# A change to a kernel

A Trainium2 kernel in Tile. Each change is traced through the code before it is run; then its result is given, and at the end why.

## The inputs

From the reference program:

~~~python
D_MODEL = 1024
BATCH = 1
SEQ = 256
DEPTH = 1
MEM_LEN = 256
CHUNK = 64
ML_HEADS = 4
ML_DV = D_MODEL // ML_HEADS
ML_DQK = ML_DV // 2
ML_QK_W = ML_HEADS * ML_DQK
ML_V_W = ML_HEADS * ML_DV
GDN_DK = 128
GDN_DV = 128
GDN_QK_HEADS = D_MODEL // GDN_DK
GDN_V_HEADS = 2 * GDN_QK_HEADS
GDN_QK_W = GDN_QK_HEADS * GDN_DK
GDN_V_W = GDN_V_HEADS * GDN_DV
GDN_CONV_CH = 2 * GDN_QK_W + GDN_V_W
CONV_K = 4
XA_HEADS = 4
XA_DH = D_MODEL // XA_HEADS
N_EXPERTS = 32
TOP_K = 4
D_EXPERT = D_MODEL
SWIGLU_LIMIT = 7.0
SWIGLU_ALPHA = 1.702
MOE_BLOCK = 256
DN_ALPHA = (2 * DEPTH) ** 0.25
DN_BETA = (8 * DEPTH) ** -0.25
LN_EPS = 1e-5
RMS_EPS = 1e-6
IN_SPLITS = (ML_QK_W, ML_QK_W, ML_V_W, ML_V_W, 2 * ML_HEADS,
             GDN_CONV_CH, GDN_V_W, GDN_V_HEADS, GDN_V_HEADS, D_MODEL, D_MODEL)
IN_W = sum(IN_SPLITS)
kernel_name = 'hybrid_mlstm_gdn_xattn_moe_deepnorm'
~~~

The reference program's inputs, by name, type and shape:

~~~text
x: float32 [1, 256, 1024]
mem: float32 [1, 256, 1024]
ln_in_g: float32 [1024]
ln_in_b: float32 [1024]
w_in: float32 [1, 1024, 11304]
ml_gate_bias: float32 [1, 8]
ml_norm_g: float32 [1, 1024]
gdn_conv_w: float32 [1, 4, 4096]
gdn_a_log: float32 [1, 16]
gdn_dt_bias: float32 [1, 16]
gdn_norm_g: float32 [1, 128]
w_branch_ml: float32 [1, 1024, 1024]
w_branch_gdn: float32 [1, 2048, 1024]
w_mix_out: float32 [1, 1024, 1024]
ln1_g: float32 [1, 1024]
ln1_b: float32 [1, 1024]
xa_wq: float32 [1, 1024, 1024]
xa_wk: float32 [1, 1024, 1024]
xa_wv: float32 [1, 1024, 1024]
xa_wo: float32 [1, 1024, 1024]
ln2_g: float32 [1, 1024]
ln2_b: float32 [1, 1024]
w_router: float32 [1, 1024, 32]
b_router: float32 [1, 32]
w_gu: float32 [1, 32, 1024, 2048]
b_gu: float32 [1, 32, 2048]
w_dn: float32 [1, 32, 1024, 1024]
b_dn: float32 [1, 32, 1024]
ln3_g: float32 [1, 1024]
ln3_b: float32 [1, 1024]
~~~

## The kernel

This version passes the check below. Parts that the changes do not touch are left out, as marked.

~~~python
from contextlib import ExitStack
import concourse.bass as bass
import concourse.tile as tile
from concourse import mybir
from concourse._compat import with_exitstack
F32 = mybir.dt.float32
F32R = mybir.dt.float32r
BF16 = mybir.dt.bfloat16
I32 = mybir.dt.int32
U32 = mybir.dt.uint32
AF = mybir.ActivationFunctionType
OP = mybir.AluOpType
AX = mybir.AxisListType
PSUM = bass.MemoryType.PSUM
DRAM = bass.MemoryType.DRAM
S = 256
D = 1024
KT = 8
CH = 64
NCH = S // CH
HQ = 8
HV = 16
MH = 4
NE = 32
CAP = 64
ALPHA = 2.0 ** 0.25
NEG = -1.0e30
RING = 20
ORD = "vmvvmvvmvvmvmmmm"
JY = 2
FILL = ["", "", "0", "gu", ""]
IY = 5
LN1Y = 1
GM_PRE = 3
R0 = 2
LY = 2
RY1 = 1
RY2 = 2
RY3 = 2
LK = 1
MQ0, MK0, MV0, MO0, MIF0 = 0, 512, 1024, 2048, 3072
CV0, GZ0, GA0, GM0, GG0 = 3080, 7176, 9224, 9256, 10280
class Block:
    def __init__(self, w2d, r0, c0, x, tm=False, first=True, last=True, evac=None, before=None, after=None):
        self.w2d, self.r0, self.c0, self.x, self.tm = w2d, r0, c0, x, tm
        self.first, self.last, self.evac, self.before, self.after = first, last, evac, before, after
        self.ps, self.half_evac = None, None
@with_exitstack
def tile_layer(ctx: ExitStack, tc: tile.TileContext, A, out, stop=None):
    nc = tc.nc
    x2 = A["x"][0]
    mem2 = A["mem"][0]
    w_in = A["w_in"][0]
    ctx.enter_context(tc.manual_schedule())
    const = ctx.enter_context(tc.tile_pool(name="const", bufs=1))
    keep = ctx.enter_context(tc.tile_pool(name="keep", bufs=1))
    dram = ctx.enter_context(tc.tile_pool(name="dram", bufs=1, space=DRAM))
    pctx = ctx.enter_context(ExitStack())
    psum = pctx.enter_context(tc.tile_pool(name="psum", bufs=1, space=PSUM))
    sm = ctx.enter_context(tc.tile_pool(name="small", bufs=2))
    rctx = ctx.enter_context(ExitStack())
    wpool = rctx.enter_context(tc.tile_pool(name="wpool", bufs=1, side="right"))
    act1 = rctx.enter_context(tc.tile_pool(name="act1", bufs=6, side="right"))
    tmp = rctx.enter_context(tc.tile_pool(name="tmp", bufs=9, side="right"))
    lctx = ctx.enter_context(ExitStack())
    act2 = lctx.enter_context(tc.tile_pool(name="act2", bufs=9))
    mk_pool = lctx.enter_context(tc.tile_pool(name="mix_small", bufs=1))
    def ps_proj(name):
        return psum.tile([128, 512], F32, name=name, tag="pp", bufs=3)
    def ps_misc(name):
        return psum.tile([128, 512], F32, name=name, tag="pt", bufs=5)
    def a1(shape, dt, name):
        return act1.tile(shape, dt, name=name, tag="a1")
    def a2(shape, dt, name):
        return act2.tile(shape, dt, name=name, tag="a2")
    def t2(shape, name, dt=F32):
        return tmp.tile(shape, dt, name=name, tag="t2")
    def bcast_row(dst, ap1d):
        nc.gpsimd.dma_start(dst, bass.AP(tensor=ap1d.tensor, offset=ap1d.offset, ap=[[0, 128], [1, D]]))
    def dump(t):
        nc.sync.dma_start(out[0].rearrange("(t p) d -> p t d", p=128), t)
    blocks = []
    sides = []
    def load(b, by_cols=False):
        b.raw = wpool.tile([128, KT, 256], F32, name="w_raw", tag="w_raw", bufs=2)
        b.hi, b.lo = [], []
        for c in range(2 if by_cols else 0):
            cs = slice(c * 128, (c + 1) * 128)
            nc.sync.dma_start(b.raw[:, :, cs],
                              b.w2d[b.r0:b.r0 + D, b.c0 + c * 128:b.c0 + (c + 1) * 128].rearrange("(k p) c -> p k c", p=128))
        for kh in range(0 if by_cols else 2):
            r0 = b.r0 + kh * 512
            nc.sync.dma_start(b.raw[:, 4 * kh:4 * kh + 4],
                              b.w2d[r0:r0 + 512, b.c0:b.c0 + 256].rearrange("(k p) c -> p k c", p=128))
    def split_part(b, c):
        if b.tm:
            shape, raw = [128, 4, 256], b.raw[:, 4 * c:4 * c + 4]
        else:
            shape, raw = [128, KT, 128], b.raw[:, :, c * 128:(c + 1) * 128]
        sp = wpool.tile([128, 2] + shape[1:], F32R, name="w_sp", tag="w_sp", bufs=4)
        hi, lo = sp[:, 0], sp[:, 1]
        nc.scalar.copy(hi, raw)
        nc.vector.tensor_sub(lo, raw, hi)
        b.hi.append(hi)
        b.lo.append(lo)
# ... lines 106 to 126 left out
    def step_sides():
        for g in list(sides):
            try:
                next(g)
            except StopIteration:
                sides.remove(g)
    def drain(g):
        if g in sides:
            for _ in g:
                pass
            sides.remove(g)
    def spawn(g):
        sides.append(g)
        try:
            next(g)
        except StopIteration:
            sides.remove(g)
        return g
    def run_blocks(seq, ahead=()):
        full = list(seq) + list(ahead)
        def get(i):
            return full[i] if i < len(full) else None
# ... lines 149 to 175 left out
    def evac_now(gen):
        for _ in gen:
            pass
    ident = const.tile([128, 128], F32, name="ident")
    imj = const.tile([128, 128], F32, name="imj")
    nc.gpsimd.iota(imj, pattern=[[1, 128]], base=0, channel_multiplier=-1, allow_small_or_imprecise_dtypes=True)
    nc.vector.tensor_scalar(ident, imj, 0.0, None, op0=OP.is_equal)
    ones = const.tile([128, 128], F32, name="ones")
    nc.vector.memset(ones, 1.0)
    eps_ln = const.tile([128, 1], F32, name="eps_ln")
    nc.vector.memset(eps_ln, 1e-5)
    eps_rms = const.tile([128, 1], F32, name="eps_rms")
# ... lines 188 to 192 left out
    hres = keep.tile([128, 2, D], F32, name="hres")
    def affine_col(dst, src, g, b, on_act):
        if on_act:
            nc.scalar.activation(dst, src, AF.Identity, bias=b, scale=g)
        else:
            nc.vector.tensor_scalar(dst, src, g, b, op0=OP.mult, op1=OP.add)
    def transpose_split(src, hi, lo, gb=None):
        for kp in range(KT // 2):
            ps = ps_misc("ps_tr").rearrange("p (k t) -> p k t", k=2)
            for t in range(2):
                for k in range(2):
                    nc.tensor.transpose(ps[:, k, t * 128:(t + 1) * 128],
                                        src[:, t, (2 * kp + k) * 128:(2 * kp + k + 1) * 128], ident)
            h = ps
            if gb is not None:
                h = t2([128, 2, S], "hT")
                for k in range(2):
                    c = 2 * kp + k
# ... lines 211 to 214 left out
    def gen_affine(gb, g, b, n):
        bcast_row(gb[:, 0], g)
        bcast_row(gb[:, 1], b)
        for _ in range(n):
            yield
        for t in range(2):
            yield
            nc.vector.tensor_mul(hres[:, t], hres[:, t], gb[:, 0])
            yield
            nc.vector.tensor_add(hres[:, t], hres[:, t], gb[:, 1])
    def small_params():
        P = {}
        P["smif"] = mk_pool.tile([128, KT, 8], F32, name="smif")
        P["sgab"] = mk_pool.tile([128, KT, 32], F32, name="sgab")
        nc.gpsimd.dma_start(P["smif"], w_in[:, MIF0:MIF0 + 8].rearrange("(k p) c -> p k c", p=128))
        nc.gpsimd.dma_start(P["sgab"], w_in[:, GA0:GA0 + 32].rearrange("(k p) c -> p k c", p=128))
        P["gb_r"] = t2([16, 128], "gb_r")
        for i, nm in enumerate(("ln_in_g", "ln_in_b")):
            nc.gpsimd.dma_start(P["gb_r"][8 * i:8 * i + 8], A[nm].rearrange("(k p) -> k p", p=128))
        rb = P["rb"] = mk_pool.tile([128, 2], F32, name="rb")
        nc.gpsimd.memset(rb, 0.0)
        def col(dst, ap, off, n, step):
            nc.gpsimd.dma_start(dst, bass.AP(tensor=ap.tensor, offset=ap.offset + off, ap=[[step, n], [1, 1]]))
        col(rb[0:4, 0:1], A["ml_gate_bias"], 0, 4, 1)
        col(rb[64:68, 0:1], A["ml_gate_bias"], 4, 4, 1)
        for par in range(2):
            col(rb[96 + 8 * par:104 + 8 * par, 0:1], A["gdn_dt_bias"], par, 8, 2)
            col(rb[96 + 8 * par:104 + 8 * par, 1:2], A["gdn_a_log"], par, 8, 2)
        P["cw_r"] = t2([128, 128], "cw_r")
        nc.gpsimd.dma_start(P["cw_r"], A["gdn_conv_w"][0].rearrange("j (t c) -> (j t) c", c=128))
        P["ng_r"] = t2([9, 128], "ng_r")
        nc.gpsimd.dma_start(P["ng_r"][0:8], A["ml_norm_g"][0].rearrange("(t c) -> t c", c=128))
        nc.gpsimd.dma_start(P["ng_r"][8:9], A["gdn_norm_g"])
        return P
    P = small_params()
# ... lines 250 to 253 left out
    mask128 = mk_pool.tile([128, 128], F32, name="mask128")
    nc.vector.tensor_scalar(mask128, imj, 0.0, NEG, op0=OP.is_lt, op1=OP.mult)
    mask_t = mk_pool.tile([128, CH], F32, name="mask_t")
    mask_n = mk_pool.tile([128, CH], F32, name="mask_n")
    for par in range(2):
# ... lines 259 to 261 left out
    sel_m = mk_pool.tile([MH, MH, 128], F32, name="sel_m")
    nc.vector.tensor_copy(sel_m, ident[:MH, :MH][:, :, None].to_broadcast([MH, MH, 128]))
    sel_p = a2([16, HQ, 2, 64], F32, "sel_p")
    r16 = mk_pool.tile([16, 2, HQ], F32, name="r16")
    nc.vector.tensor_copy(r16, ident[:16, :16].rearrange("r (p h) -> r p h", p=2))
    nc.vector.tensor_copy(sel_p, r16.rearrange("r p h -> r h p")[:, :, :, None].to_broadcast([16, HQ, 2, 64]))
    rst = mk_pool.tile([96, 2, 3, HQ], F32, name="rst")
    nc.vector.memset(rst, 0.0)
    for q in range(3):
        nc.vector.tensor_copy(rst[32 * q:32 * q + 16, :, q, :], r16)
    sgn = mk_pool.tile([128, 1], F32, name="sgn")
    nc.vector.memset(sgn[:96], -1.0)
    nc.vector.memset(sgn[96:], 1.0)
    nc.gpsimd.tensor_copy(wsm[:, :, 0:4], P["smif"][:, :, 0:4])
    nc.gpsimd.tensor_copy(wsm[:, :, 64:68], P["smif"][:, :, 4:8])
    gab = P["sgab"].rearrange("p k (w h two) -> p k w two h", w=2, two=2)
    for par in range(2):
        nc.gpsimd.tensor_copy(wsm[:, :, 96 + 8 * par:104 + 8 * par], gab[:, :, 0, par])
# ... lines 280 to 285 left out
    kT_d = dram.tile([128, KT * S], F32, name="kT_d")
    C = {}
    def gen_ln_in():
        st = sm.tile([128, 2, 2, 6], F32, name="ln_st0")
        mv = sm.tile([128, 2, 4], F32, name="ln_mv0")
        for t in range(2):
            for i in range(2):
                nc.vector.bn_stats(st[:, t, i], hres[:, t, i * 512:(i + 1) * 512])
            nc.vector.bn_aggr(mv[:, t, 0:2], st[:, t])
        nc.scalar.activation(mv[:, :, 2], mv[:, :, 1], AF.Sqrt, bias=eps_ln)
        nc.vector.reciprocal(mv[:, :, 3], mv[:, :, 2])
        yield
        for t in range(2):
            nc.vector.tensor_scalar(hres[:, t], hres[:, t], mv[:, t, 0:1], mv[:, t, 3:4], op0=OP.subtract, op1=OP.mult)
        pg = ps_misc("ps_gbin")
        nc.tensor.transpose(pg[:, :16], P["gb_r"], ident[:16, :16])
        gbc = mk_pool.tile([128, 16], F32, name="gbc_in")
        nc.vector.tensor_copy(gbc, pg[:, :16])
        for _ in range(LY):
            yield
        for i, _ in enumerate(transpose_split(hres, hT_hi, hT_lo, gbc)):
            if i % LK == LK - 1:
                yield
    def ev_xk(u):
        def f(ps):
            nc.scalar.copy(kT_sp[:, 2 * u:2 * u + 2], ps)
            if u == 3:
                nc.gpsimd.dma_start(kT_d, kT_sp.rearrange("p k t -> p (k t)"))
            return
            yield
        return f
    def gen_rows0():
        fac = C["fac"] = mk_pool.tile([128, 1], F32, name="fac")
# ... lines 319 to 322 left out
        pv = ps_misc("ps_vec")
        nc.tensor.transpose(pv[:, 0:128], P["cw_r"], ident)
        nc.tensor.transpose(pv[:, 128:137], P["ng_r"], ident[:9, :9])
        cw = C["cw"] = mk_pool.tile([128, 4, 32], F32, name="cw")
        nc.vector.tensor_copy(cw, pv[:, 0:128].rearrange("p (j t) -> p j t", j=4))
        ng = C["ng"] = mk_pool.tile([128, 9], F32, name="ng")
# ... lines 329 to 331 left out
    def gen_rows():
        rb, fac = P["rb"], C["fac"]
        ps = ps_misc("ps_small")
# ... lines 335 to 338 left out
        stack = C["stack"] = mk_pool.tile([96, S], F32, name="stack")
        nc.vector.memset(stack, 0.0)
        L = slice(64, 112)
        R = a2([128, 8, S], F32, "row_tmp")
        rows, sp_u, sp_w, sp_l, cum, dmul = (R[:, i] for i in range(6))
        li = R[0:MH, 6]
        bcum = R[0:MH, 7]
        nc.vector.tensor_scalar(rows[L], ps[L, :S], rb[L, 0:1], sgn[L], op0=OP.add, op1=OP.mult)
        nc.vector.tensor_scalar(li, ps[0:4, :S], rb[0:4, 0:1], None, op0=OP.add)
        nc.scalar.activation(sp_w[L], rows[L], AF.Abs)
        nc.scalar.activation(sp_u[L], sp_w[L], AF.Exp, scale=-1.0)
        nc.vector.memset(dmul, 1.0)
        for c in range(NCH):
            nc.vector.memset(dmul[96:128, c * CH:c * CH + 1], 0.0)
        nc.vector.tensor_scalar(sp_w[L], sp_u[L], 1.0, None, op0=OP.add)
        yield
        nc.scalar.activation(sp_l[L], sp_w[L], AF.Ln)
        nc.scalar.activation(stack[32:48], ps[32:48, :S], AF.Sigmoid)
        nc.vector.scalar_tensor_tensor(sp_u[L], sp_w[L], 1.0, sp_u[L], op0=OP.subtract, op1=OP.subtract)
        nc.vector.reciprocal(sp_w[L], sp_w[L])
        yield
        nc.vector.tensor_mul(sp_u[L], sp_u[L], sp_w[L])
        nc.vector.tensor_sub(sp_l[L], sp_l[L], sp_u[L])
        nc.vector.scalar_tensor_tensor(rows[L], rows[L], 0.0, sp_l[L], op0=OP.max, op1=OP.add)
        nc.vector.tensor_scalar(rows[L], rows[L], fac[L], None, op0=OP.mult)
        nc.vector.tensor_tensor_scan(cum[L], dmul[L], rows[L], 0.0, op0=OP.mult, op1=OP.add)
        for _ in range(RY1):
            yield
        nc.scalar.copy(stack[0:16], cum[96:112])
        nc.vector.tensor_copy(stack[64:80].rearrange("r (c i) -> r c i", i=CH),
                              cum[96:112].rearrange("r (c i) -> r c i", i=CH)[:, :, CH - 1:CH].to_broadcast([16, NCH, CH]))
        nc.scalar.copy(bcum, cum[64:68])
        for _ in range(RY2):
            yield
        gam = stack[0:16]
        ma = rows[0:MH]
        nc.vector.tensor_sub(ma, li, bcum)
        nc.vector.memset(sp_u[0:MH], 0.0)
        mc = C["mc"] = mk_pool.tile([MH, S], F32, name="mc")
        nc.vector.tensor_tensor_scan(mc, sp_u[0:MH], ma, 0.0, op0=OP.add, op1=OP.max)
        mfl = sp_w[0:MH]
        nc.vector.tensor_add(mfl, bcum, mc)
        pg = ps_misc("ps_gcol")[:, :NCH * 24].rearrange("p (c q h) -> p c q h", c=NCH, q=3)
        for c in range(NCH):
            for par in range(2):
                nc.tensor.matmul(pg[par * 64:par * 64 + 64, c], stack[:, c * CH:(c + 1) * CH],
                                 rst[:, par], start=True, stop=True)
        gcol = C["gcol"] = mk_pool.tile([128, NCH, 3, HQ], F32, name="gcol")
        nc.vector.tensor_copy(gcol, pg)
        edec = C["edec"] = mk_pool.tile([128, NCH, HQ], F32, name="edec")
        nc.vector.tensor_sub(edec, gcol[:, :, 2], gcol[:, :, 0])
        nc.scalar.activation(edec, edec, AF.Exp)
        egam = C["egam"] = mk_pool.tile([128, NCH, HQ], F32, name="egam")
        nc.scalar.activation(egam, gcol[:, :, 0], AF.Exp)
        for _ in range(RY3):
            yield
        pe = ps_misc("ps_gtot")
        pe1 = pe[:, :NCH * HV].rearrange("p (c h) -> p c h", c=NCH)
        for c in range(NCH):
            nc.tensor.matmul(pe1[:, c], gam[:, c * CH + CH - 1:c * CH + CH].to_broadcast([16, 128]),
                             r16.rearrange("r p h -> r h p"), start=True, stop=True)
        pc = pe[:, 128:144].rearrange("p (t q h) -> p t q h", t=2, q=2)
        for t in range(2):
            nc.tensor.transpose(pc[:, t, 0], ma[:, t * 128:(t + 1) * 128], ident[:MH, :MH])
            nc.tensor.transpose(pc[:, t, 1], mfl[:, t * 128:(t + 1) * 128], ident[:MH, :MH])
        egt = C["egt"] = mk_pool.tile([128, NCH, HV], F32, name="egt")
        nc.scalar.activation(egt, pe1, AF.Exp)
        mflo = C["mflo"] = mk_pool.tile([128, 2, MH], F32, name="mflo")
        nc.scalar.activation(mflo, pc[:, :, 1], AF.Exp, scale=-1.0)
        mcol = C["mcol"] = mk_pool.tile([128, 2, MH], F32, name="mcol")
        nc.vector.tensor_copy(mcol, pc[:, :, 0])
    def gen_decay():
        gcol, gam = C["gcol"], C["stack"][0:16]
        e_t = C["e_t"] = a2([128, HQ, NCH, CH], F32, "e_t")
        e_n = C["e_n"] = a2([128, HQ, NCH, CH], F32, "e_n")
        et2 = e_t.rearrange("p h c i -> p (h c) i")
        en2 = e_n.rearrange("p h c i -> p (h c) i")
        for hp in range(4):
# ... lines 417 to 421 left out
            gc = gcol[:, :, 0, hs].rearrange("p c h -> p h c")
            nc.vector.tensor_tensor(e_t[:, hs], pd, gc[:, :, :, None].to_broadcast([128, 2, NCH, CH]), op=OP.subtract)
            ms = slice(8 * hp, 8 * hp + 8)
            nc.vector.scalar_tensor_tensor(en2[:, ms], et2[:, ms], -1.0, mask_n[:, None, :].to_broadcast([128, 8, CH]),
                                           op0=OP.mult, op1=OP.add)
            nc.vector.tensor_tensor(et2[:, ms], et2[:, ms], mask_t[:, None, :].to_broadcast([128, 8, CH]), op=OP.add)
            yield
        for hp in range(2):
            ms = slice(16 * hp, 16 * hp + 16)
            nc.scalar.activation(en2[:, ms], en2[:, ms], AF.Exp)
            nc.scalar.activation(et2[:, ms], et2[:, ms], AF.Exp)
    kq, vP, kdt = [], [], []
    ssk = mk_pool.tile([128, HQ, NCH], F32, name="ssk")
    ssq = mk_pool.tile([128, HQ, NCH], F32, name="ssq")
    b2 = mk_pool.tile([128, NCH, HQ], F32, name="b2")
    begam = mk_pool.tile([128, NCH, HQ], F32, name="begam")
    rbeta = mk_pool.tile([128, NCH, HQ], F32, name="rbeta")
    def conv_taps(ps, ch0):
        cw = C["cw"]
        y = t2([128, 2, S], "cv_y")
        for c in range(2):
            nc.scalar.activation(y[:, c], ps[:, c], AF.Copy, scale=cw[:, 3, ch0 + c:ch0 + c + 1])
        for j in range(1, 4):
            for c in range(2):
                nc.vector.scalar_tensor_tensor(y[:, c, j:], ps[:, c, :S - j], cw[:, 3 - j, ch0 + c:ch0 + c + 1],
                                               y[:, c, j:], op0=OP.mult, op1=OP.add)
        return y
    def ev_k(u, is_q):
        def f(ps):
            if not kq:
                for i in range(2):
                    kq.append(a2([128, 4, NCH, 2, CH], F32, f"kq{i}"))
                    kdt.append(a2([128, 4, NCH, 128], F32, f"kdt{i}"))
            y = conv_taps(ps, 2 * u + (0 if is_q else 8))
            yield
            kd = a1([128, 2, 8, 128], F32, "kdup")
            dup = kd[:, 0].rearrange("p (h c) (a i) -> p h c a i", h=2, a=2)
            nc.scalar.activation(dup.rearrange("p h c a i -> p (h c) a i"),
                                 y.rearrange("p h (c i) -> p (h c) i", i=CH)[:, :, None, :].to_broadcast([128, 8, 2, CH]),
                                 AF.Silu)
            g, h0 = u // 2, 2 * (u % 2)
            nc.gpsimd.tensor_copy(kq[g][:, h0:h0 + 2, :, int(is_q)].rearrange("p h c i -> p (h c) i"),
                                  dup[:, :, :, 0].rearrange("p h c i -> p (h c) i"))
            sq = kd[:, 1]
            nc.scalar.activation(sq, dup.rearrange("p h c a i -> p (h c) (a i)"), AF.Square)
            yield
            yield
            p = ps_misc("ps_sq")
            for m in range(8):
                nc.tensor.matmul(p[:, m:m + 1], sq[:, m], ones[:, 0:1], start=True, stop=True)
            nc.vector.tensor_copy((ssq if is_q else ssk)[:, 2 * u:2 * u + 2], p[:, 0:8].rearrange("p (h c) -> p h c", h=2))
            if is_q:
                return
            for hh in range(2):
                pk = ps_misc("ps_kt").rearrange("p (c d) -> p c d", c=NCH)
                for c in range(NCH):
                    nc.tensor.transpose(pk[:, c], dup[:, hh, c].rearrange("p a i -> p (a i)"), ident)
                for c in range(NCH):
                    nc.scalar.activation(kdt[g][:, h0 + hh, c], pk[:, c], AF.Copy,
                                         scale=C["edec"][:, c, 2 * u + hh:2 * u + hh + 1])
                yield
        return f
    def gen_kk():
        e_t, e_n, gcol = C["e_t"], C["e_n"], C["gcol"]
        t = sm.tile([128, NCH, HQ], F32, name="b2_t")
        nc.vector.tensor_scalar(t, ssk.rearrange("p h c -> p c h"), 1e-6, None, op0=OP.add)
        nc.vector.reciprocal(b2, t)
        nc.vector.tensor_mul(b2, b2, gcol[:, :, 1])
        nc.scalar.activation(t, t, AF.Sqrt)
        nc.vector.reciprocal(t, t)
        nc.vector.tensor_mul(rbeta, t, gcol[:, :, 1])
        nc.vector.tensor_mul(begam, b2, C["egam"])
        for hh in range(HQ):
            pk = ps_misc("ps_kk").rearrange("p (c w i) -> p c w i", c=NCH, w=2)
            kv = kq[hh // 4][:, hh % 4]
            for c in range(NCH):
                for par in range(2):
                    nc.tensor.matmul(pk[par * 64:par * 64 + 64, c], kv[:, c, 0], kv[:, c].rearrange("p w i -> p (w i)"),
                                     start=True, stop=True)
            nc.vector.tensor_mul(e_n[:, hh], e_n[:, hh], b2[:, :, hh][:, :, None].to_broadcast([128, NCH, CH]))
            nc.vector.tensor_mul(e_n[:, hh], e_n[:, hh], pk[:, :, 0])
            nc.vector.tensor_mul(e_t[:, hh], e_t[:, hh], pk[:, :, 1])
            yield
    def gen_inv():
        a_n = C["e_n"]
        an2 = a_n.rearrange("p h c j -> p (h c) j")
        a_d = dram.tile([4, 32, 32, 32], F32, name="a_d")
# ... lines 509 to 518 left out
        for _ in range(4):
# ... lines 520 to 529 left out
        for par in range(2):
            nc.gpsimd.memset(x_t[par * 64 + 32:par * 64 + 64, :, 0:32], 0.0)
        xt_d = dram.tile([4, 32, 32, 32], F32, name="xt_d")
        x_d = dram.tile([2, 32, 32, 32], F32, name="x_d")
        nc.gpsimd.dma_start(xt_d.rearrange("q m j i -> (q m) j i"), xmt)
        for par in range(2):
# ... lines 536 to 540 left out
        for par in range(2):
# ... lines 542 to 544 left out
        for _ in range(IY):
# ... lines 546 to 584 left out
    oss = mk_pool.tile([128, NCH, HQ], F32, name="oss")
    def gen_scan():
# ... lines 587 to 590 left out
        for c in range(NCH):
            V = {}
            def key_state(g):
                gs = slice(4 * g, 4 * g + 4)
                p = ps_misc("ps_ks").rearrange("p (h d) -> p h d", h=4)
                for k in range(4):
                    for par in range(2):
                        nc.tensor.matmul(p[par * 64:par * 64 + 64, k], kq[g][:, k, c, 0], st[:, 4 * g + k, par],
                                         start=True, stop=True)
                t1 = t2([128, 4, 128], "sc_t")
                nc.vector.tensor_mul(t1, p, begam[:, c, gs][:, :, None].to_broadcast([128, 4, 128]))
                nc.vector.tensor_sub(vP[g][:, :, c], vP[g][:, :, c], t1)
# ... lines 603 to 618 left out
            def update(g):
                gs = slice(4 * g, 4 * g + 4)
                if c + 1 < NCH:
# ... lines 622 to 625 left out
                    for par in range(2):
# ... lines 627 to 630 left out
                        if c:
                            nc.vector.tensor_add(st[:, gs, par], st[:, gs, par], p)
                        else:
                            nc.vector.tensor_copy(st[:, gs, par], p)
            def output(g):
                gs = slice(4 * g, 4 * g + 4)
                o = vP[g][:, :, c]
                p = ps_misc("ps_o").rearrange("p (h d) -> p h d", h=4)
                for k in range(4):
                    for par in range(2):
                        q = slice(par * 64, par * 64 + 64)
                        nc.tensor.matmul(p[q, k], attn[q, 4 * g + k, c], V[g][q, k], start=True, stop=True)
                if c:
                    nc.vector.tensor_add(o, o, p)
                else:
                    nc.vector.tensor_copy(o, p)
                osq = t2([128, 4, 128], "o_sq")
                nc.scalar.activation(osq, o, AF.Square)
                nc.vector.tensor_reduce(oss[:, c, gs], osq, axis=AX.X, op=OP.add)
            if c:
                key_state(0)
# ... lines 652 to 660 left out
            yield
            output(1)
        t = sm.tile([128, NCH, HQ], F32, name="os_t")
        nc.vector.tensor_scalar(t, ssq.rearrange("p h c -> p c h"), 128e-6, 128e-12, op0=OP.mult, op1=OP.add)
        nc.vector.scalar_tensor_tensor(t, oss, 1.0 / 128.0, t, op0=OP.mult, op1=OP.add)
        nc.scalar.activation(t, t, AF.Sqrt)
        nc.vector.reciprocal(t, t)
        oT = C["oT"] = [a2([128, KT, S], F32, f"oT{g}") for g in range(2)]
        for g in range(2):
            for c in range(NCH):
# ... lines 671 to 674 left out
                for k in range(4):
                    nc.tensor.transpose(p[:, k].rearrange("p a t -> p (a t)"), o[:, k], ident)
                nc.scalar.activation(oT[g].rearrange("p (h a) t -> p h a t", a=2)[:, :, :, c * CH:(c + 1) * CH], p,
                                     AF.Copy, scale=C["ng"][:, 8:9])
    M = {}
    def ev_mqk(u):
        def f(ps):
            if "qk" not in M:
                M["qk"] = a1([128, 2, MH, S], F32, "mqk")
            nc.scalar.activation(M["qk"][:, u // 2, 2 * (u % 2):2 * (u % 2) + 2], ps, AF.Copy,
                                 scale=1.0 if u < 2 else 128.0 ** -0.5)
            return
            yield
        return f
    def ev_mv(u):
        def f(ps):
            if "v" not in M:
                M["v"] = a1([128, 2, MH, 256], F32, "mvt")
            nc.scalar.copy(M["v"][:, :, u], ps)
            return
            yield
        return f
    def gen_mlstm():
        mqk, mvt, mc, mcol, mflo = M["qk"], M["v"], C["mc"], C["mcol"], C["mflo"]
        hm = M["h"] = a1([128, 2, D], F32, "hm")
        v4 = mk_pool.tile([128, 3, MH, 2], F32, name="ml_v")
        E = {}
# ... lines 702 to 748 left out
    def ev_gm(u):
        def f(ps):
            if "gm" not in M:
                M["gm"] = a1([128, KT, S], F32, "gm")
            nc.scalar.activation(M["gm"][:, 2 * u:2 * u + 2], ps, AF.Sigmoid)
            return
            yield
        return f
# ... lines 757 to 778 left out
    def ev_yml(u):
        def f(ps):
            m = M["gm"][:, 2 * u:2 * u + 2]
            nc.vector.tensor_mul(m, m, ps)
            return
            yield
        return f
    og = []
    def ev_gz(u):
        def f(ps):
            drain(C["scan"])
            if len(og) <= u // 4:
                og.append((a2([128, KT, S], F32R, f"og_hi{u // 4}"), a2([128, KT, S], F32R, f"og_lo{u // 4}")))
            sg = t2([128, 2, S], "gate_s")
            nc.scalar.activation(sg, ps, AF.Silu)
            hi, lo = og[u // 4]
            ks = slice(2 * (u % 4), 2 * (u % 4) + 2)
            nc.vector.tensor_mul(sg, sg, C["oT"][u // 4][:, ks])
            yield
            nc.scalar.copy(hi[:, ks], sg)
            nc.vector.tensor_sub(lo[:, ks], sg, hi[:, ks])
        return f
    mT = []
    def ev_gg(u):
        def f(ps):
            if "gg" not in M:
                M["gg"] = a1([128, 4, 2, S], F32, "gg")
            nc.scalar.activation(M["gg"][:, u], ps, AF.Sigmoid)
            return
            yield
        return f
    def ev_yg(u):
        def f(ps):
            if not mT:
                mT.extend([a1([128, KT, S], F32R, "mT_hi"), a1([128, KT, S], F32R, "mT_lo")])
            sg = M["gg"][:, u]
            ks = slice(2 * u, 2 * u + 2)
            for c in range(2):
                nc.vector.tensor_mul(sg[:, c], sg[:, c], ps[c])
            nc.vector.tensor_add(sg, sg, M["gm"][:, ks])
            nc.scalar.copy(mT[0][:, ks], sg)
            nc.vector.tensor_sub(mT[1][:, ks], sg, mT[0][:, ks])
            return
            yield
        return f
    LN = {}
    def ev_res(which, u):
        def f(ps, t=slice(0, 2)):
            if which not in LN:
                LN[which] = (sm.tile([128, 2, 4, 6], F32, name=f"ln_st{which}"), sm.tile([128, 2, 4], F32, name=f"ln_mv{which}"))
            cs = slice(u * 256, (u + 1) * 256)
            nc.vector.scalar_tensor_tensor(hres[:, t, cs], hres[:, t, cs], ALPHA, ps, op0=OP.mult, op1=OP.add)
            for i in (range(2) if isinstance(t, slice) else [t]):
                nc.vector.bn_stats(LN[which][0][:, i, u], hres[:, i, cs])
            return
            yield
        return f
    def ev_norm(which):
        def f(ps, t):
            for _ in ev_res(which, 3)(ps, t):
                pass
            st, mv = LN[which]
            nc.vector.bn_aggr(mv[:, t, 0:2], st[:, t])
            nc.scalar.activation(mv[:, t, 2:3], mv[:, t, 1:2], AF.Sqrt, bias=eps_ln)
            nc.vector.reciprocal(mv[:, t, 3:4], mv[:, t, 2:3])
            nc.vector.tensor_scalar(hres[:, t], hres[:, t], mv[:, t, 0:1], mv[:, t, 3:4], op0=OP.subtract, op1=OP.mult)
        return f
# ... lines 846 to 849 left out
    for u, is_q in ((0, 1), (1, 1), (0, 0), (2, 1), (1, 0), (3, 1), (2, 0), (3, 0)):
# ... lines 851 to 871 left out
    for i, _ in enumerate(transpose_split(mt, memT_hi, memT_lo)):
# ... lines 873 to 880 left out
    def start_kk():
        def g():
            yield from gen_kk()
            yield from gen_inv()
            while C.get("v_done", 0) < HQ:
                yield
            yield from gen_scan()
        C["scan"] = spawn(g())
    conv[10].before = start_kk
    def start_decay():
        spawn(gen_decay())
# ... lines 892 to 917 left out
    XA = {}
    def gen_mem2():
        mt2 = a1([128, 2, D], F32, "mem_t2")
        nc.gpsimd.dma_start(mt2, mem2.rearrange("(t p) d -> p t d", p=128))
        XA["m_hi"] = a1([128, KT, S], F32R, "memT2_hi")
        XA["m_lo"] = a1([128, KT, S], F32R, "memT2_lo")
        for _ in range(3):
            yield
        yield from transpose_split(mt2, XA["m_hi"], XA["m_lo"])
# ... lines 927 to 937 left out
    late = ctx.enter_context(tc.tile_pool(name="late", bufs=1, reuse_waits="tile"))
    ring1 = ctx.enter_context(tc.tile_pool(name="ring1", bufs=6, reuse_waits="tile"))
    xctx = ctx.enter_context(ExitStack())
    xa2 = xctx.enter_context(tc.tile_pool(name="xa2", bufs=3, reuse_waits="tile"))
    def ax(shape, dt, name):
        return xa2.tile(shape, dt, name=name, tag="ax")
    W = {"n": 0, "pool2": None, "t": {}}
    def load_expert_tile():
# ... lines 946 to 951 left out
        if r < 6:
            w = ring1.tile([128, 2 * D], F32, name="ew1", tag="ew1")
        elif r < 12:
            w = a1([128, 2 * D], F32, "ew2")
        elif r < 14:
            w = wpool.tile([128, 2 * D], F32, name="ew3", tag="w_raw", bufs=2)
        elif r < 18:
            w = wpool.tile([128, 2 * D], F32, name="ew4", tag="w_sp", bufs=4)
        else:
            w = W["pool2"].tile([128, 2 * D], F32, name="ew5", tag="ew5")
# ... lines 962 to 969 left out
    gbr = late.tile([32, 128], F32, name="gbr")
    for i, nm in enumerate(("ln1_g", "ln1_b", "ln2_g", "ln2_b")):
        nc.gpsimd.dma_start(gbr[8 * i:8 * i + 8], A[nm].rearrange("o (k p) -> (o k) p", p=128))
    gbc = late.tile([128, 32], F32, name="gbc")
    wr = late.tile([128, KT, NE], F32, name="wr")
    nc.gpsimd.dma_start(wr, A["w_router"][0].rearrange("(k p) e -> p k e", p=128))
    br = late.tile([1, NE], F32, name="br")
    nc.gpsimd.dma_start(br, A["b_router"])
    bgu = late.tile([128, 512], F32, name="bgu")
    for g in range(4):
        nc.gpsimd.dma_start(bgu[g * 32:(g + 1) * 32], A["b_gu"][0, :, g * 512:(g + 1) * 512])
    bdn = late.tile([128, 512], F32, name="bdn")
# ... lines 982 to 984 left out
    io32 = late.tile([128, NE], F32, name="io32")
    nc.gpsimd.iota(io32, pattern=[[1, NE]], base=0, channel_multiplier=0, allow_small_or_imprecise_dtypes=True)
    io64 = late.tile([128, CAP], F32, name="io64")
    nc.gpsimd.iota(io64, pattern=[[1, CAP]], base=1, channel_multiplier=0, allow_small_or_imprecise_dtypes=True)
    tri = late.tile([128, 128], BF16, name="tri")
    nc.vector.tensor_scalar(tri, imj, 0.0, None, op0=OP.is_gt)
    ones_b = late.tile([128, 128], BF16, name="ones_b")
    nc.vector.memset(ones_b, 1.0)
    def affine2(dst, src, k, on_act):
        affine_col(dst, src, gbc[:, 16 + k:17 + k], gbc[:, 24 + k:25 + k], on_act)
    def gen_ln1():
        pg2 = ps_misc("ps_g2")
        nc.tensor.transpose(pg2[:, :32], gbr, ident[:32, :32])
        nc.vector.tensor_copy(gbc, pg2[:, :32])
        hi = XA["h_hi"] = a1([128, KT, S], F32R, "h1T_hi")
        lo = XA["h_lo"] = a1([128, KT, S], F32R, "h1T_lo")
        for _ in range(LN1Y):
            yield
        yield from transpose_split(hres, hi, lo, gbc)
        kT = XA["kT"] = a1([128, KT, S], F32, "kT")
        nc.gpsimd.dma_start(kT.rearrange("p k t -> p (k t)"), kT_d)
        yield from gen_affine(ax([128, 2, D], F32, "ln1_gb"), A["ln1_g"], A["ln1_b"], 6)
    RT = {}
    def gen_router():
        wrg = RT["w"] = late.tile([128, KT, NE], F32, name="wrg")
# ... lines 1010 to 1014 left out
        rb = RT["b"] = late.tile([1, NE], F32, name="rbias")
# ... lines 1016 to 1022 left out
    def ev_xv(u):
        def f(ps):
            if "v" not in XA:
                XA["v"] = a1([128, 2, D], F32, "xv")
            nc.scalar.copy(XA["v"][:, :, u * 256:(u + 1) * 256], ps)
            return
            yield
        return f
    def attention(hd, q):
# ... lines 1032 to 1036 left out
        v4 = sm.tile([128, 2, 4], F32, name="x_v")
# ... lines 1038 to 1063 left out
    def ev_xq(u):
        def f(ps):
            q = t2([128, 2, S], "x_q")
            nc.scalar.activation(q, ps, AF.Copy, scale=1.0 / 16.0)
            yield
            yield from attention(u, q)
        return f
# ... lines 1071 to 1073 left out
    def fetch(to):
        def f():
            if W["n"] < to:
                load_expert_tile()
        return f
    def fetch_all(to):
        def f():
            while W["n"] < to:
                load_expert_tile()
        return f
    for b in xv_b + xq_b:
        b.before = fetch(6)
# ... lines 1086 to 1097 left out
        b.ps = [(ps_proj if b is wo_b[0] else ps_misc)("ps_proj%d" % c)[:, :256] for c in range(2)]
# ... lines 1099 to 1134 left out
    moe = ctx.enter_context(tc.tile_pool(name="moe", bufs=1, reuse_waits="tile"))
    W["pool2"] = ctx.enter_context(tc.tile_pool(name="ring4", bufs=2, reuse_waits="tile"))
    zT = W["pool2"].tile([128, KT, S], F32, name="zT", tag="ew5")
    fetch_all(RING - 1)()
    def m2(shape, name, dt=F32):
        return tmp.tile(shape, dt, name=name, tag="t2")
    z = hres
    def to_zT(t, ps2):
        for kq in range(2):
            ps = ps2[kq].rearrange("p (k t) -> p k t", k=4)
            for k in range(4):
                kk = 4 * kq + k
                nc.tensor.transpose(ps[:, k], z[:, t, kk * 128:(kk + 1) * 128], ident)
            (nc.vector.tensor_copy if t and kq else nc.scalar.copy)(zT[:, 4 * kq:4 * kq + 4, t * 128:(t + 1) * 128], ps)
    def logits(t, ps):
        nc.tensor.matmul(ps[:, :NE], ones[0:1, :], RT["b"], start=True, stop=False)
        for k in range(KT):
            nc.tensor.matmul(ps[:, :NE], zT[:, k, t * 128:(t + 1) * 128], RT["w"][:, k], start=False, stop=k == KT - 1)
        return ps[:, :NE]
# ... lines 1154 to 1156 left out
    psum = ctx.enter_context(tc.tile_pool(name="psum2", bufs=1, space=PSUM, reuse_waits="tile"))
    pacc = [[psum.tile([128, 512], F32, name=f"pacc{t}{n}") for n in range(2)] for t in range(2)]
    def ps_x(name):
        return psum.tile([128, 512], F32, name=name, tag="px", bufs=2)
    def ps_gu(name):
        return psum.tile([128, 512], F32, name=name, tag="pgu", bufs=2)
    top = moe.tile([128, 2, 8], F32, name="top")
    tix = moe.tile([128, 2, 8], U32, name="tix")
    oh4 = moe.tile([128, 2, 4, NE], F32, name="oh4")
    rtb = moe.tile([128, 2, NE], BF16, name="rtb")
    def residual(t, n):
        for k in range(4):
            nc.tensor.matmul(pacc[t][n][:, k * 128:(k + 1) * 128], zT[:, 4 * n + k, t * 128:(t + 1) * 128],
                             RT["dg"][n][:, k], start=k == 0, stop=False, skip_group_check=True)
    def gu_bias(e, i):
        w = ps_gu("ps_u" if i else "ps_g")
        for n in range(2):
            g = 2 * i + n
            nc.tensor.matmul(w[n * 64:n * 64 + 64],
                             ident[g * 32:(g + 1) * 32, g * 32 + e:g * 32 + e + 1].to_broadcast([NE, CAP]),
                             bgu[g * 32:(g + 1) * 32], start=True, stop=False,
                             tile_position=(g * 32, n * 64))
        return w
    gu0 = []
    def fill(i):
        for c in FILL[i]:
            if c in "gu":
                gu0.append(gu_bias(0, "gu".index(c)))
            else:
                residual(*divmod(int(c), 2))
# ... lines 1187 to 1205 left out
    pos = moe.tile([128, 2, NE], F32, name="pos")
    nc.vector.scalar_tensor_tensor(pos, pp[:, 0:2], 1.0, rtb, op0=OP.add, op1=OP.mult)
    EB = 2
    XG = {}
    def gather(b, part=slice(0, EB)):
        if b not in XG:
            XG[b] = (moe.tile([128, 2, EB, CAP], F32, name="oh"), moe.tile([128, KT, EB, CAP], F32, name="xg"))
# ... lines 1213 to 1227 left out
    cnt = moe.tile([128, NE], F32, name="cnt")
# ... lines 1229 to 1232 left out
    w4 = moe.tile([128, 2, 4], F32, name="w4")
    wsum = moe.tile([128, 2, 2], F32, name="wsum")
# ... lines 1235 to 1241 left out
    gate = moe.tile([128, 2, NE], F32, name="gate")
    nc.vector.tensor_reduce(gate, oh4.rearrange("p t k e -> p t e k"), axis=AX.X, op=OP.add)
    ov = moe.tile([128, NE], F32, name="ov")
    nc.vector.tensor_scalar(ov, cnt, float(CAP), None, op0=OP.is_gt)
    zr32 = moe.tile([128, NE], F32, name="zr32")
    nc.vector.memset(zr32, 0.0)
    rank = moe.tile([128, NE], F32, name="rank")
    nc.vector.tensor_tensor_scan(rank, zr32, ov, 0.0, op0=OP.add, op1=OP.add)
    nov = moe.tile([1, 1], I32, name="nov")
    nc.vector.tensor_copy(nov, rank[0:1, NE - 1:NE])
    gov = moe.tile([128, 2, NE], F32, name="gov")
    nc.vector.scalar_tensor_tensor(gov, pos, float(CAP), gate, op0=OP.is_gt, op1=OP.mult)
    def gates_transposed():
        pgt = ps_x("ps_gT")
        gT = m2([128, S], "gT")
        g2 = m2([128, 2, 2, 64], "g2")
        nc.vector.memset(g2, ALPHA)
        nc.vector.tensor_copy(g2[:, :, :, 0:NE], gate[:, :, None, :].to_broadcast([128, 2, 2, NE]))
        for t in range(2):
            nc.tensor.transpose(pgt[:, t * 128:(t + 1) * 128], g2[:, t].rearrange("p a e -> p (a e)"), ident)
        nc.vector.tensor_copy(gT, pgt[:, :S])
        return gT
    def swiglu(pg, pu):
        g = m2([128, 512], "sw_g")
        nc.vector.tensor_scalar(g, pg, 7.0, None, op0=OP.min)
        sg = m2([128, 512], "sw_s")
        nc.scalar.activation(sg, g, AF.Sigmoid, scale=1.702)
        u = m2([128, 512], "sw_u")
        nc.vector.tensor_scalar(u, pu, 7.0, -7.0, op0=OP.min, op1=OP.max)
        nc.vector.scalar_tensor_tensor(g, u, 1.0, g, op0=OP.add, op1=OP.mult)
        nc.vector.tensor_mul(g, g, sg)
        return g
    def combine(e, ct, y):
        for t in range(2):
            for n in range(2):
                q = slice(n * 64, n * 64 + 64)
                nc.tensor.matmul(pacc[t][n], ct[q, t * 128:(t + 1) * 128], y[q], start=False, stop=e == NE - 1,
                                 skip_group_check=True)
    st3 = moe.tile([128, 2, 2, 6], F32, name="ln_st3")
    mv3 = moe.tile([128, 2, 2], F32, name="ln_mv3")
    sd3 = moe.tile([128, 4], F32, name="ln_sd3")
    def ln3_stats():
        for t in range(2):
            for n in range(2):
                nc.vector.bn_stats(st3[:, t, n], pacc[t][n])
            nc.vector.bn_aggr(mv3[:, t], st3[:, t])
        nc.scalar.activation(sd3[:, 0:2], mv3[:, :, 1], AF.Sqrt, bias=eps_ln)
        nc.vector.reciprocal(sd3[:, 0:2], sd3[:, 0:2])
        nc.vector.scalar_tensor_tensor(sd3[:, 2:4], mv3[:, :, 0], -1.0, sd3[:, 0:2], op0=OP.mult, op1=OP.mult)
    def overflow(ovt, brow, ovw):
        hT, aT = ovt[:, 0], ovt[:, 1]
        cur = moe.tile([128, 1], F32, name="cur")
        nc.vector.memset(cur, 1.0)
        sel = moe.tile([128, NE], F32, name="ov_sel")
        gc = moe.tile([128, 4], F32, name="ov_gc")
        scr = moe.tile([128, NE], F32, name="ov_scr")
        eid = moe.tile([1, 1], I32, name="ov_eid")
# ... lines 1299 to 1393 left out
        py = ps_x("ps_y")
# ... lines 1395 to 1402 left out
    for e in range(NE):
        while W["n"] < min(NE * 12, 12 * (e + 1) + RING - (e == 0)):
            load_expert_tile()
        if e == NE - 1:
            gb3 = ring1.tile([128, 2, D], F32, name="ln3_gb", tag="ew1")
# ... lines 1408 to 1425 left out
_INS = ['x', 'mem', 'ln_in_g', 'ln_in_b', 'w_in', 'ml_gate_bias', 'ml_norm_g', 'gdn_conv_w', 'gdn_a_log',
# ... lines 1427 to 1429 left out
def kernel(**inputs):
# ... lines 1431 to 1437 left out
    for name in _INS:
        a = _np.ascontiguousarray(inputs[name])
        arrays[f"in_{name}_dram"] = a
        aps[name] = nc.dram_tensor(f"in_{name}_dram", a.shape, _mybir.dt.from_np(a.dtype), kind="ExternalInput").ap()
    out = nc.dram_tensor("out_0_dram", (1, S, D), _mybir.dt.from_np(_np.dtype("float32")), kind="ExternalOutput").ap()
# ... lines 1443 to 1447 left out
~~~

## The check

Each version is built for the chip and then run in the instruction-level simulator with its race detector on. The run must end, and the outputs must be finite and agree with the reference within bounds. A version can fail by a data race, a semaphore race, a deadlock, NaN or inf, wrong values, a read of memory that it has not written, or a refusal by the build. The simulator fills memory that was never written with NaN and refuses most reads of bytes that still belong to an earlier tile. Tile gives a tile its slot at its first write; tiles of one tag take their slots in the order in which the code first writes them, while other ready work may be reordered; a deadlock over slots is found when the kernel is built.

## Change 1, to the kernel above

~~~diff
--- before.py
+++ after.py
@@ -34,10 +34,10 @@
 GM_PRE = 3
 R0 = 2
 LY = 2
-RY1 = 1
-RY2 = 2
-RY3 = 2
-LK = 1
+LY0 = 2
+LY1 = 1
+RY = [1, 1, 1, 0, 1, 1]
+LK = 2
 MQ0, MK0, MV0, MO0, MIF0 = 0, 512, 1024, 2048, 3072
 CV0, GZ0, GA0, GM0, GG0 = 3080, 7176, 9224, 9256, 10280
 class Block:
@@ -224,10 +224,6 @@
             nc.vector.tensor_add(hres[:, t], hres[:, t], gb[:, 1])
     def small_params():
         P = {}
-        P["smif"] = mk_pool.tile([128, KT, 8], F32, name="smif")
-        P["sgab"] = mk_pool.tile([128, KT, 32], F32, name="sgab")
-        nc.gpsimd.dma_start(P["smif"], w_in[:, MIF0:MIF0 + 8].rearrange("(k p) c -> p k c", p=128))
-        nc.gpsimd.dma_start(P["sgab"], w_in[:, GA0:GA0 + 32].rearrange("(k p) c -> p k c", p=128))
         P["gb_r"] = t2([16, 128], "gb_r")
         for i, nm in enumerate(("ln_in_g", "ln_in_b")):
             nc.gpsimd.dma_start(P["gb_r"][8 * i:8 * i + 8], A[nm].rearrange("(k p) -> k p", p=128))
@@ -240,6 +236,10 @@
         for par in range(2):
             col(rb[96 + 8 * par:104 + 8 * par, 0:1], A["gdn_dt_bias"], par, 8, 2)
             col(rb[96 + 8 * par:104 + 8 * par, 1:2], A["gdn_a_log"], par, 8, 2)
+        P["smif"] = mk_pool.tile([128, KT, 8], F32, name="smif")
+        P["sgab"] = mk_pool.tile([128, KT, 32], F32, name="sgab")
+        nc.gpsimd.dma_start(P["smif"], w_in[:, MIF0:MIF0 + 8].rearrange("(k p) c -> p k c", p=128))
+        nc.gpsimd.dma_start(P["sgab"], w_in[:, GA0:GA0 + 32].rearrange("(k p) c -> p k c", p=128))
         P["cw_r"] = t2([128, 128], "cw_r")
         nc.gpsimd.dma_start(P["cw_r"], A["gdn_conv_w"][0].rearrange("j (t c) -> (j t) c", c=128))
         P["ng_r"] = t2([9, 128], "ng_r")
@@ -288,13 +288,16 @@
     def gen_ln_in():
         st = sm.tile([128, 2, 2, 6], F32, name="ln_st0")
         mv = sm.tile([128, 2, 4], F32, name="ln_mv0")
+        for _ in range(LY0):
+            yield
         for t in range(2):
             for i in range(2):
                 nc.vector.bn_stats(st[:, t, i], hres[:, t, i * 512:(i + 1) * 512])
             nc.vector.bn_aggr(mv[:, t, 0:2], st[:, t])
         nc.scalar.activation(mv[:, :, 2], mv[:, :, 1], AF.Sqrt, bias=eps_ln)
         nc.vector.reciprocal(mv[:, :, 3], mv[:, :, 2])
-        yield
+        for _ in range(LY1):
+            yield
         for t in range(2):
             nc.vector.tensor_scalar(hres[:, t], hres[:, t], mv[:, t, 0:1], mv[:, t, 3:4], op0=OP.subtract, op1=OP.mult)
         pg = ps_misc("ps_gbin")
@@ -351,33 +354,28 @@
         for c in range(NCH):
             nc.vector.memset(dmul[96:128, c * CH:c * CH + 1], 0.0)
         nc.vector.tensor_scalar(sp_w[L], sp_u[L], 1.0, None, op0=OP.add)
-        yield
+        for _ in range(RY[0]):
+            yield
         nc.scalar.activation(sp_l[L], sp_w[L], AF.Ln)
-        nc.scalar.activation(stack[32:48], ps[32:48, :S], AF.Sigmoid)
         nc.vector.scalar_tensor_tensor(sp_u[L], sp_w[L], 1.0, sp_u[L], op0=OP.subtract, op1=OP.subtract)
         nc.vector.reciprocal(sp_w[L], sp_w[L])
-        yield
+        for _ in range(RY[1]):
+            yield
+        nc.scalar.activation(stack[32:48], ps[32:48, :S], AF.Sigmoid)
         nc.vector.tensor_mul(sp_u[L], sp_u[L], sp_w[L])
         nc.vector.tensor_sub(sp_l[L], sp_l[L], sp_u[L])
         nc.vector.scalar_tensor_tensor(rows[L], rows[L], 0.0, sp_l[L], op0=OP.max, op1=OP.add)
         nc.vector.tensor_scalar(rows[L], rows[L], fac[L], None, op0=OP.mult)
         nc.vector.tensor_tensor_scan(cum[L], dmul[L], rows[L], 0.0, op0=OP.mult, op1=OP.add)
-        for _ in range(RY1):
+        for _ in range(RY[2]):
             yield
         nc.scalar.copy(stack[0:16], cum[96:112])
         nc.vector.tensor_copy(stack[64:80].rearrange("r (c i) -> r c i", i=CH),
                               cum[96:112].rearrange("r (c i) -> r c i", i=CH)[:, :, CH - 1:CH].to_broadcast([16, NCH, CH]))
         nc.scalar.copy(bcum, cum[64:68])
-        for _ in range(RY2):
+        for _ in range(RY[3]):
             yield
         gam = stack[0:16]
-        ma = rows[0:MH]
-        nc.vector.tensor_sub(ma, li, bcum)
-        nc.vector.memset(sp_u[0:MH], 0.0)
-        mc = C["mc"] = mk_pool.tile([MH, S], F32, name="mc")
-        nc.vector.tensor_tensor_scan(mc, sp_u[0:MH], ma, 0.0, op0=OP.add, op1=OP.max)
-        mfl = sp_w[0:MH]
-        nc.vector.tensor_add(mfl, bcum, mc)
         pg = ps_misc("ps_gcol")[:, :NCH * 24].rearrange("p (c q h) -> p c q h", c=NCH, q=3)
         for c in range(NCH):
             for par in range(2):
@@ -390,7 +388,16 @@
         nc.scalar.activation(edec, edec, AF.Exp)
         egam = C["egam"] = mk_pool.tile([128, NCH, HQ], F32, name="egam")
         nc.scalar.activation(egam, gcol[:, :, 0], AF.Exp)
-        for _ in range(RY3):
+        for _ in range(RY[4]):
+            yield
+        ma = rows[0:MH]
+        nc.vector.tensor_sub(ma, li, bcum)
+        nc.vector.memset(sp_u[0:MH], 0.0)
+        mc = C["mc"] = mk_pool.tile([MH, S], F32, name="mc")
+        nc.vector.tensor_tensor_scan(mc, sp_u[0:MH], ma, 0.0, op0=OP.add, op1=OP.max)
+        mfl = sp_w[0:MH]
+        nc.vector.tensor_add(mfl, bcum, mc)
+        for _ in range(RY[5]):
             yield
         pe = ps_misc("ps_gtot")
         pe1 = pe[:, :NCH * HV].rearrange("p (c h) -> p c h", c=NCH)
@@ -431,8 +438,10 @@
             nc.scalar.activation(en2[:, ms], en2[:, ms], AF.Exp)
             nc.scalar.activation(et2[:, ms], et2[:, ms], AF.Exp)
     kq, vP, kdt = [], [], []
-    ssk = mk_pool.tile([128, HQ, NCH], F32, name="ssk")
-    ssq = mk_pool.tile([128, HQ, NCH], F32, name="ssq")
+    ss = mk_pool.tile([128, NCH, 16], F32, name="ss")
+    sel16 = mk_pool.tile([128, 31], F32, name="sel16")
+    nc.gpsimd.memset(sel16, 0.0)
+    nc.gpsimd.memset(sel16[:, 15:16], 1.0)
     b2 = mk_pool.tile([128, NCH, HQ], F32, name="b2")
     begam = mk_pool.tile([128, NCH, HQ], F32, name="begam")
     rbeta = mk_pool.tile([128, NCH, HQ], F32, name="rbeta")
@@ -454,28 +463,41 @@
                     kdt.append(a2([128, 4, NCH, 128], F32, f"kdt{i}"))
             y = conv_taps(ps, 2 * u + (0 if is_q else 8))
             yield
-            kd = a1([128, 2, 8, 128], F32, "kdup")
-            dup = kd[:, 0].rearrange("p (h c) (a i) -> p h c a i", h=2, a=2)
+            kd = a1([128, 8, 128], F32, "kdup")
+            dup = kd.rearrange("p (h c) (a i) -> p h c a i", h=2, a=2)
             nc.scalar.activation(dup.rearrange("p h c a i -> p (h c) a i"),
                                  y.rearrange("p h (c i) -> p (h c) i", i=CH)[:, :, None, :].to_broadcast([128, 8, 2, CH]),
                                  AF.Silu)
             g, h0 = u // 2, 2 * (u % 2)
             nc.gpsimd.tensor_copy(kq[g][:, h0:h0 + 2, :, int(is_q)].rearrange("p h c i -> p (h c) i"),
                                   dup[:, :, :, 0].rearrange("p h c i -> p (h c) i"))
-            sq = kd[:, 1]
-            nc.scalar.activation(sq, dup.rearrange("p h c a i -> p (h c) (a i)"), AF.Square)
-            yield
-            yield
-            p = ps_misc("ps_sq")
-            for m in range(8):
-                nc.tensor.matmul(p[:, m:m + 1], sq[:, m], ones[:, 0:1], start=True, stop=True)
-            nc.vector.tensor_copy((ssq if is_q else ssk)[:, 2 * u:2 * u + 2], p[:, 0:8].rearrange("p (h c) -> p h c", h=2))
+            sq = t2([128, 2, S], "k_sq")
+            nc.scalar.activation(sq.rearrange("p h (c i) -> p (h c) i", i=CH),
+                                 dup[:, :, :, 0].rearrange("p h c i -> p (h c) i"), AF.Square)
+            yield
+            yield
+            if "ps_ss" not in C:
+                C["ps_ss"] = ps_misc("ps_ss")[:16, :S]
+            for hh in range(2):
+                r = 2 * u + hh + (0 if is_q else HQ)
+                nc.tensor.matmul(C["ps_ss"], sel16[:, 15 - r:31 - r], sq[:, hh],
+                                 start=is_q and u + hh == 0, stop=not is_q and 2 * u + hh == HQ - 1)
             if is_q:
                 return
             for hh in range(2):
+                if u == 3 and hh:
+                    p = ps_misc("ps_ssc")[:, :NCH * 16].rearrange("p (c h) -> p c h", c=NCH)
+                    for c in range(NCH):
+                        for par in range(2):
+                            nc.tensor.matmul(p[par * 64:par * 64 + 64, c], ss_r[:, c * CH:(c + 1) * CH],
+                                             ident[:16, :16], start=True, stop=True)
+                    nc.vector.tensor_copy(ss, p)
                 pk = ps_misc("ps_kt").rearrange("p (c d) -> p c d", c=NCH)
                 for c in range(NCH):
                     nc.tensor.transpose(pk[:, c], dup[:, hh, c].rearrange("p a i -> p (a i)"), ident)
+                if u == 3 and hh == 0:
+                    ss_r = t2([16, S], "ss_r")
+                    nc.vector.tensor_copy(ss_r, C["ps_ss"])
                 for c in range(NCH):
                     nc.scalar.activation(kdt[g][:, h0 + hh, c], pk[:, c], AF.Copy,
                                          scale=C["edec"][:, c, 2 * u + hh:2 * u + hh + 1])
@@ -483,8 +505,9 @@
         return f
     def gen_kk():
         e_t, e_n, gcol = C["e_t"], C["e_n"], C["gcol"]
+        yield
         t = sm.tile([128, NCH, HQ], F32, name="b2_t")
-        nc.vector.tensor_scalar(t, ssk.rearrange("p h c -> p c h"), 1e-6, None, op0=OP.add)
+        nc.vector.tensor_scalar(t, ss[:, :, HQ:], 1e-6, None, op0=OP.add)
         nc.vector.reciprocal(b2, t)
         nc.vector.tensor_mul(b2, b2, gcol[:, :, 1])
         nc.scalar.activation(t, t, AF.Sqrt)
@@ -661,7 +684,7 @@
             yield
             output(1)
         t = sm.tile([128, NCH, HQ], F32, name="os_t")
-        nc.vector.tensor_scalar(t, ssq.rearrange("p h c -> p c h"), 128e-6, 128e-12, op0=OP.mult, op1=OP.add)
+        nc.vector.tensor_scalar(t, ss[:, :, :HQ], 128e-6, 128e-12, op0=OP.mult, op1=OP.add)
         nc.vector.scalar_tensor_tensor(t, oss, 1.0 / 128.0, t, op0=OP.mult, op1=OP.add)
         nc.scalar.activation(t, t, AF.Sqrt)
         nc.vector.reciprocal(t, t)
~~~

### Trace

1. Hunks in order.
 - Constants: RY1..RY3 become LY0, LY1 and the six-entry RY; LK goes from 1 to 2.
 - `small_params`: the `smif` and `sgab` tiles and loads move below the `rb` loads.
 - `gen_ln_in`: LY0 yields before the statistics, LY1 after.
 - `gen_rows`: yields retimed; the sigmoid into `stack[32:48]` moves one yield later; the `ma`, `mc`, `mfl` group moves below `egam`.
 - `ssk`, `ssq` become `ss` [128,4,16] and `sel16` [128,31].
 - `ev_k`: `kdup` shrinks to [128,8,128]; the squares go to a `t2` tile; the sums accumulate in one PSUM tile `ps_ss` (tag `pt`) over eight evacuations; `ss_r` (`t2`) and `ps_ssc` (`pt`) turn them into columns.
 - `gen_kk` gains a leading `yield`; it and `gen_scan` read slices of `ss`.

2. Constants. Are the removed names still used? The three RY loops are all rewritten with `RY[0]` to `RY[5]`, six entries for six indices. LK stays used by `i % LK == LK - 1`. No printed use of an old name remains.

3. `small_params`. Each moved tile is written by its DMA before `nc.gpsimd.tensor_copy(wsm[:, :, 0:4], P["smif"]...)`, which comes after `P = small_params()`. `gb_r`, `cw_r`, `ng_r` keep their order in tag `t2`. Nothing depends on the moved pair being first.

4. `gen_ln_in`. Could `hT` now be finished too late? Yields before: 1 + LY 2 + n, where n is the number of yields of `transpose_split` (its end is left out). Now: 2 + 1 + 2 + n//2. For one yield per `kp`, n = 4 and both totals are 7; a larger n makes the new total smaller. With i = 0..3 and LK = 2, yields fall after i = 1 and 3, and every iteration still runs. The normalisation itself moves from the second step to the fourth. The spawn sites of this generator and of the first affine are left out, so their relative order is not visible; no printed line puts a `hres` reader ahead of the normalisation.

5. `gen_rows`, sigmoid. `ps` is written once and not reused, so a later read of `ps[32:48, :S]` sees the same bytes, and `stack[32:48]` is still written before the `ps_gcol` matmuls read `stack`. The matmuls also need rows 0..15 and 64..79, both written just before `RY[3]`; zero yields there only joins two steps. The rest is covered by the memset.

6. `gen_rows`, moved group. It reads `li` (R[0:4,6]) and `bcum` (R[0:4,7]), written earlier and not overwritten. It writes `rows[0:4]`, `sp_u[0:4]`, `sp_w[0:4]`; the earlier work uses partitions 64..111 of those. `gam` is `stack[0:16]`, untouched by the move. The transposes of `ma` and `mfl` follow. Total yields fall from 7 to 5, so `C["mc"]` and `C["gcol"]` appear after fewer steps (gcol after 3, formerly 5), never more. Closed by counting.

7. `sel16` indexing. The single one is in column 15. Slice `15 - r:31 - r` puts it at local column r. r = 0: columns 15..30, local 0. r = 8: columns 7..22, local 8. r = 15: columns 0..15, local 15. All lie inside 31 columns. The matmul gives [16,256], row r being the sum over 128 partitions of `sq[:, hh]`, other rows adding zero. q uses rows 0..7, k rows 8..15.

8. Shapes and operands of `sq`. The output view is [128,8,64] and the input `dup[:, :, :, 0]` is [128,2,4,64] merged to [128,8,64], the same view that the `kq` copy already takes. All 512 columns of `sq` are written. Both matmul operands are F32 in SBUF, the output 256 fp32 columns in one bank. The later copy reads partitions 0..15 of PSUM by the vector engine, which may read it.

9. Accumulation flags. Order in the loop: q0, q1, k0, q2, k1, q3, k2, k3. `start=is_q and u + hh == 0` is true only for q0, hh = 0; q0, hh = 1 gives False, and every k gives 0. `stop` is true only at k3, hh = 1. The Trainium skill's PSUM page says a starting matmul clears bits over its bank and written quadrants, and later ones add where bits are set. Does another group clear them midway? PSUM tiles are padded to a bank, so the starts of `ps_kt` or `ps_gcol` fall in other banks. The first matmul sets all 256 columns; the remaining fifteen add. Each evacuation has the same three yields before its matmul, so generators stepped in spawn order keep q0 first and k3 last; the stepping inside `run_blocks` is left out.

10. Reading `ps_ss`. At k3, both hh matmuls are emitted, then the hh = 0 trip emits the `ss_r` copy, after all sixteen. `ss_r` is a local of the same `f`, bound at hh = 0 and used at hh = 1 after one yield. `ps_ssc[par*64 + i, c, h]` = `ss_r[h, c*64 + i]`, eight single-shot products with K = 16, M = 64; the copy to `ss` covers 128 x 4 x 16. The two halves write different partitions, the four c values different columns, nothing accumulates.

11. Does `gen_kk` read `ss` before it is written? k3 steps: 1 taps, 2 Silu and Square, 3 empty, 4 sums and hh = 0, 5 hh = 1 with `tensor_copy(ss, p)`. Formerly `ssk` was written at step 4 and read inside `spawn` at `conv[10].before`, so the passing code requires step 4 before the spawn. Now the spawn only reaches the new `yield`; the read comes at a following `step_sides`, which walks `list(sides)` in order, and a live k3 was appended earlier, so its step 5 is emitted first. Slices `ss[:, :, HQ:]` and `[:HQ]` are [128,4,8], equal to `t`; the values match the old [p,c,h] layout.

12. `pt` slots. `ps_ss` stays live from q0's step 4 to k3's step 4, leaving four of five slots. Could an in-order queue block? A cycle needs five more tiles open at once in emission order. The printed users `ps_kt`, `ps_gcol`, `ps_gtot` and `ps_vec` open and close inside one step; `ps_small` spans two yields. That makes about three open tiles. Would a strict rotation hit `ps_ss`? Tile takes slots from a free pool, and tag `a1` already mixes tiles of unequal life: `mqk`, `gm` and `gg` live far longer than `kdup`. The `pd` lines of `gen_decay` and most of `gen_mlstm` are left out, so the count is incomplete there.

13. `t2` slots. `k_sq` (2048 bytes) lives from step 2 to 4, `cv_y` from 1 to 2, `ss_r` for about one step. `cw_r`, `ng_r` and `gb_r` are read early. Two or three overlapping evacuations need some six of nine slots. `kdup` halves in bytes within an `a1` slot. `mk_pool` grows by 124 bytes before padding; too little to total.

14. Weighing. The riskiest new access is the read of `ss` in `gen_kk`; the leading `yield` with the ordered walk of `sides` closes it. Next is the long-lived `ps_ss`, which the count of open tiles lets through. Remaining doubt lies in unseen spawn sites and slot holders. No fault was found; the version is expected to pass.

Verdict before the run: it passes the check (chance of passing: 80 in 100).

### Result

The version passed the check.

## Why change 1 passed

A near version read memory that it had not written, or went out of bounds:

~~~text
RuntimeError: Attempt to read data for sbuf tensor ss_159 (id: 34) accessed memory that's uninitialized
~~~

From that version to this one:

~~~diff
--- before.py
+++ after.py
@@ -486,24 +486,25 @@
                 return
             for hh in range(2):
+                if u == 3 and hh:
+                    p = ps_misc("ps_ssc")[:, :NCH * 16].rearrange("p (c h) -> p c h", c=NCH)
+                    for c in range(NCH):
+                        for par in range(2):
+                            nc.tensor.matmul(p[par * 64:par * 64 + 64, c], ss_r[:, c * CH:(c + 1) * CH],
+                                             ident[:16, :16], start=True, stop=True)
+                    nc.vector.tensor_copy(ss, p)
                 pk = ps_misc("ps_kt").rearrange("p (c d) -> p c d", c=NCH)
                 for c in range(NCH):
                     nc.tensor.transpose(pk[:, c], dup[:, hh, c].rearrange("p a i -> p (a i)"), ident)
+                if u == 3 and hh == 0:
+                    ss_r = t2([16, S], "ss_r")
+                    nc.vector.tensor_copy(ss_r, C["ps_ss"])
                 for c in range(NCH):
                     nc.scalar.activation(kdt[g][:, h0 + hh, c], pk[:, c], AF.Copy,
                                          scale=C["edec"][:, c, 2 * u + hh:2 * u + hh + 1])
-                if u == 3 and hh == 0:
-                    ss_r = t2([16, S], "ss_r")
-                    nc.vector.tensor_copy(ss_r, C["ps_ss"])
                 yield
-            if u == 3:
-                p = ps_misc("ps_ssc")[:, :NCH * 16].rearrange("p (c h) -> p c h", c=NCH)
-                for c in range(NCH):
-                    for par in range(2):
-                        nc.tensor.matmul(p[par * 64:par * 64 + 64, c], ss_r[:, c * CH:(c + 1) * CH], ident[:16, :16],
-                                         start=True, stop=True)
-                nc.vector.tensor_copy(ss, p)
         return f
     def gen_kk():
         e_t, e_n, gcol = C["e_t"], C["e_n"], C["gcol"]
+        yield
         t = sm.tile([128, NCH, HQ], F32, name="b2_t")
         nc.vector.tensor_scalar(t, ss[:, :, HQ:], 1e-6, None, op0=OP.add)
~~~

The weak place is the order between the writer and the reader of `ss`. `ev_k` for u = 3, k, writes it with `nc.vector.tensor_copy(ss, p)`; `gen_kk` reads it with `nc.vector.tensor_scalar(t, ss[:, :, HQ:], ...)`. Tile derives a dependency from accesses already traced, so a read issued before the only write has nothing to depend on.

In the near version the copy stood after the `hh` loop, so it was issued at the sixth step of that generator (three yields, then one per `hh`). `gen_kk` had no leading `yield`, and `spawn` calls `next(g)` at once, so `conv[10].before` issued the read immediately. The message names `ss_159` as uninitialized, which fits: the read was issued ahead of that copy.

The passing version closes the gap from both ends. The copy is issued in the `hh == 1` trip, the fifth step, and the new `yield` delays the read to the next pass over `sides`. The older code wrote `ssk` at the fourth step and passed with the read made inside `spawn`, so the fourth step was already done there. `for g in list(sides)` then steps the evacuation before `gen_kk`, if it was appended first, as is likely; the stepping inside `run_blocks` is left out. The two edits were run only together; either alone is not run.

On a chip. No chip run of this version is shown, and a pass in the simulator leaves that open.

The trace in hindsight. Step 11 decided it: it put the write at step 5, the old write at step 4, and the first read one pass after the spawn. The near version's message confirms that this place was the live risk. Step 11 rested on left-out lines for "a live k3 was appended earlier", since most of `run_blocks` is not printed. Step 12's "about three open tiles" and step 13's "some six of nine slots" were partial counts over left-out code. The pass settles that no slot deadlock, space refusal or broken accumulation in `ps_ss` arises in the checked run.

To carry over. When generators stepped in turn build a shared tile in a later step than before, count the writer's yields against the reader's, including the first `next` made inside `spawn`: a read traced before the write gets no dependency on it.
